# A change to a kernel

A Trainium2 kernel in Tile. Each change is traced through the code before it is run; then its result is given, and at the end why.

## The inputs

From the reference program:

~~~python
D_MODEL = 1024
BATCH = 1
SEQ = 256
DEPTH = 2
MEM_LEN = 256
EPS = 1e-6
D_FF = 2816
CONV_WIDTH = 3
CONV_CH = D_MODEL // 2
SWA_HEADS = 8
SWA_KV_HEADS = 2
SWA_HEAD_DIM = 64
WINDOW = 128
MOBA_HEADS = 8
MOBA_KV_HEADS = 4
MOBA_HEAD_DIM = D_MODEL // MOBA_HEADS
MOBA_BLOCK = 256
MOBA_TOPK = 3
MOBA_Q_CHUNK = 16
REL_BUCKETS = 32
REL_MAX_DIST = 128
REL_HEADS = SWA_HEADS
XA_HEADS = 4
XA_HEAD_DIM = 128
XA_W = XA_HEADS * XA_HEAD_DIM
N_EVEN = (DEPTH + 1) // 2
N_ODD = DEPTH // 2
SWA_Q_W = SWA_HEADS * SWA_HEAD_DIM
SWA_KV_W = SWA_KV_HEADS * SWA_HEAD_DIM
EVEN_IN = 3 * CONV_CH + SWA_Q_W + 2 * SWA_KV_W
EVEN_MIX = CONV_CH + SWA_Q_W
MOBA_Q_W = MOBA_HEADS * MOBA_HEAD_DIM
MOBA_KV_W = MOBA_KV_HEADS * MOBA_HEAD_DIM
ODD_IN = MOBA_Q_W + 2 * MOBA_KV_W
kernel_name = 'hybrid_shortconv_swa_moba_macaron'
_drawn_inputs = setup_inputs
def setup_inputs(seed: int = 0) -> dict:
    key = jax.random.key(seed)
    ks = jax.random.split(key, 32)
    f32 = jnp.float32
    def w(k, shape, fan_in):
        return jax.random.normal(k, shape, f32) * fan_in ** -0.5
    def gain(k, shape):
        return 1.0 + 0.02 * jax.random.normal(k, shape, f32)
    return {
        'x': jax.random.normal(ks[0], (BATCH, SEQ, D_MODEL), f32),
        'mem': jax.random.normal(ks[1], (BATCH, MEM_LEN, D_MODEL), f32),
        'ffn1_norm': gain(ks[2], (DEPTH, D_MODEL)),
        'ffn1_w_gate': w(ks[3], (DEPTH, D_MODEL, D_FF), D_MODEL),
        'ffn1_w_up': w(ks[4], (DEPTH, D_MODEL, D_FF), D_MODEL),
        'ffn1_w_down': w(ks[5], (DEPTH, D_FF, D_MODEL), D_FF),
        'mix_norm': gain(ks[6], (DEPTH, D_MODEL)),
        'ev_w_in': w(ks[7], (N_EVEN, D_MODEL, EVEN_IN), D_MODEL),
        'ev_conv_w': w(ks[8], (N_EVEN, CONV_WIDTH, CONV_CH), CONV_WIDTH),
        'ev_sinks': 0.5 * jax.random.normal(ks[9], (N_EVEN, SWA_HEADS), f32),
        'ev_w_out': w(ks[10], (N_EVEN, EVEN_MIX, D_MODEL), EVEN_MIX),
        'od_w_in': w(ks[11], (N_ODD, D_MODEL, ODD_IN), D_MODEL),
        'od_w_out': w(ks[12], (N_ODD, MOBA_Q_W, D_MODEL), MOBA_Q_W),
        'rel_bias': 0.2 * jax.random.normal(ks[13], (REL_BUCKETS, REL_HEADS), f32),
        'xa_norm': gain(ks[14], (DEPTH, D_MODEL)),
        'xa_w_q': w(ks[15], (DEPTH, D_MODEL, XA_W), D_MODEL),
        'xa_w_kv': w(ks[16], (DEPTH, D_MODEL, 2 * XA_W), D_MODEL),
        'xa_w_o': w(ks[17], (DEPTH, XA_W, D_MODEL), XA_W),
        'mem_norm': gain(ks[18], (D_MODEL,)),
        'ffn2_norm': gain(ks[19], (DEPTH, D_MODEL)),
        'ffn2_w_gate': w(ks[20], (DEPTH, D_MODEL, D_FF), D_MODEL),
        'ffn2_w_up': w(ks[21], (DEPTH, D_MODEL, D_FF), D_MODEL),
        'ffn2_w_down': w(ks[22], (DEPTH, D_FF, D_MODEL), D_FF),
        'final_norm': gain(ks[23], (D_MODEL,)),
    }
def setup_inputs(seed=0):
    import zlib
    import numpy as np
    out = dict(_drawn_inputs(seed))
    spreads = {}
    factors = {'ffn1_norm': 4.157,
     'ev_sinks': 5.402,
     'xa_norm': 8.0,
     'mem_norm': 8.0,
     'ffn2_norm': 6.158,
     'final_norm': 2.901}
    for name, (base, spread) in spreads.items():
        noise = np.random.default_rng([zlib.crc32(name.encode()), seed]).standard_normal(out[name].shape)
        drawn = base * np.exp(spread * noise) if base else spread * noise
        out[name] = __import__('jax').numpy.asarray(drawn.astype(out[name].dtype))
    for name, factor in factors.items():
        out[name] = (out[name] * factor).astype(out[name].dtype)
    return out
~~~

## The kernel

This version passes the check below.

~~~python
import heapq
import math
from collections import deque
from contextlib import ExitStack
from itertools import chain
import numpy as np
import concourse.bacc as bacc
import concourse.bass as bass
import concourse.tile as tile
from concourse import mybir
from concourse.bass_utils import run_bass_kernel_spmd
from concourse.masks import make_identity
F32 = mybir.dt.float32
F32R = mybir.dt.float32r
AF = mybir.ActivationFunctionType
ALU = mybir.AluOpType
AX = mybir.AxisListType
PSUM = bass.MemoryType.PSUM
DRAM = bass.MemoryType.DRAM
P = 128
D = 1024
KT = D // P
S = 256
FF = 2816
FT = FF // P
DEPTH = 2
EPS = 1e-6
NEG = -1e30
BUCKETS = 32
MAX_DIST = 128
WINDOW = 128
WARM = 8
BLK = 8
CHUNK = 16
SIDE = 4
FIRST = KT * SIDE
STEP = S + SIDE * P
NTILES = 4 * (2 * KT * FT + FT * KT) + KT * 18 + KT * KT + KT * 16 + KT * KT + 2 * (KT * 12 + 4 * KT)
NORMS = ["ffn1_norm", "mix_norm", "xa_norm", "ffn2_norm"]
VCOL = {(n, l): (i * DEPTH + l) * KT for i, n in enumerate(NORMS) for l in range(DEPTH)}
VCOL["mem_norm"] = len(NORMS) * DEPTH * KT
VCOL["conv"] = VCOL["mem_norm"] + KT
VCOL["sinks"] = VCOL["conv"] + 3 * 4
NVEC = VCOL["sinks"] + 8
class Stream:
    AHEAD_BLOCKS = 4
    AHEAD_CHUNKS = 3
    BUFS = 5
    def __init__(self, nc, scalar, vector, pool, first, src):
        self.nc, self.pool, self.first, self.src = nc, pool, first, src
        self.scalar, self.vector = scalar, vector
        self.order = []
        self.raw, self.split = {}, {}
        self.n_loaded = FIRST // BLK
        self.n_split = 0
        self.due = deque()
        self.n_due = 0
        self.fine = False
        self.part = None
        self.pin = None
    def _raw(self):
        return self.pool.tile([P, CHUNK * P], F32, name="raw", bufs=4)
    def load_first(self):
        rows = []
        for k in range(KT):
            if k % 2 == 0:
                t = self.raw[k // 2] = self._raw()
            o = k % 2 * STEP
            cuts = (0, S + P, STEP) if k == 0 else (0, STEP)
            for i, j in zip(cuts, cuts[1:]):
                (self.nc.scalar if k == 1 else self.nc.sync).dma_start(t[:, o + i:o + j], self.first[k][:, i:j])
            rows.append(t[:, o:o + S])
        return rows
    def chunk_of(self, b):
        if b * BLK < FIRST:
            return b, (S, STEP + S)
        c, o = divmod(b * BLK - FIRST, CHUNK)
        return FIRST // BLK + c, (o * P, (o + BLK // 2) * P)
    def _load_to(self, n):
        while self.n_loaded < min(n, FIRST // BLK + (NTILES - FIRST) // CHUNK):
            c = self.n_loaded
            t = self.raw[c] = self._raw()
            self.nc.sync.dma_start(t, self.src[c - FIRST // BLK])
            self.n_loaded += 1
    def _due_to(self, n):
        while self.n_due < min(n, NTILES // BLK):
            self.due.append(self.n_due)
            self.n_due += 1
    def begin(self):
        b = self.due.popleft()
        c, (left, right) = self.chunk_of(b)
        self._load_to(c + 1)
        hi = self.pool.tile([P, BLK * P], F32R, name="whi", bufs=self.BUFS)
        lo = self.pool.tile([P, BLK * P], F32R, name="wlo", bufs=self.BUFS)
        self.split[b] = (hi, lo)
        self.split.pop(b - self.BUFS, None)
        self.n_split = b + 1
        return hi, lo, self.raw[c], left, right
    def piece(self, block, i, j):
        hi, lo, raw, left, right = block
        o = left + i * P if i < BLK // 2 else right + (i - BLK // 2) * P
        src, at = raw[:, o:o + (j - i) * P], slice(i * P, j * P)
        for ins in (self.scalar.activation(hi[:, at], src, AF.Copy),
                    self.vector.tensor_tensor(lo[:, at], src, hi[:, at].bitcast(F32), op=ALU.subtract)):
            if self.pin:
                self.pin(ins)
    def step(self):
        if self.part:
            self.piece(self.part, BLK // 2, BLK)
            self.part = None
        elif self.due:
            self.part = self.begin()
            self.piece(self.part, 0, BLK // 2)
    def fill(self):
        if self.part:
            self.step()
        if not self.due:
            return
        block = self.begin()
        cuts = (0, BLK // 2, BLK) if self.fine else (0, BLK)
        for i, j in zip(cuts, cuts[1:]):
            self.piece(block, i, j)
    def flush(self):
        while self.due or self.part:
            self.fill()
    def take(self, name, layer, row, col, n=1, rows=1):
        i = len(self.order)
        for k in range(n):
            at = k % 2 * P
            self.order.append((name, layer, row, col + k * P, 1) if n == 1 else
                              (name, layer, row, col + 2 * at + k // 2, 2) if rows == 1 else
                              (name, layer, row + at, col + k // 2, 2))
        b, o = divmod(i, BLK)
        assert o + n <= BLK and n in (1, 4)
        self._load_to(self.chunk_of(b)[0] + 1 + self.AHEAD_CHUNKS)
        self._due_to(b + 1 + self.AHEAD_BLOCKS)
        while self.n_split <= b:
            self.fill()
        if self.part and self.n_split == b + 1 and o + n > BLK // 2:
            self.step()
        hi, lo = self.split[b]
        return hi[:, o * P:(o + n) * P], lo[:, o * P:(o + n) * P]
class Engine:
    def __init__(self, engine, tc, order):
        self.engine, self.tc, self.order = engine, tc, order
    def __getattr__(self, name):
        fn = getattr(self.engine, name)
        def go(*args, **kw):
            ins = fn(*args, **kw)
            return self.tc.keep_in_program_order(ins) if self.order.kept else ins
        return go
class Order:
    def __init__(self):
        self.t = 0.0
        self.tasks = []
        self.n = 0
        self.kept = False
    def after(self, delay, fn, cost):
        heapq.heappush(self.tasks, (self.t + delay, self.n, fn, cost))
        self.n += 1
    def run(self, fillers):
        fillers = deque(fillers)
        while self.tasks or fillers:
            if self.tasks and self.tasks[0][0] <= self.t:
                self._task()
                continue
            ready = fillers[0][0]() if fillers else math.inf
            if ready <= self.t or (fillers and not self.tasks):
                _, fn, cost = fillers.popleft()
                self.t = max(self.t, ready if ready < math.inf else self.t)
                self.t += cost
                fn()
            elif self.tasks and self.tasks[0][0] <= ready:
                self.t = self.tasks[0][0]
                self._task()
            else:
                self.t = ready
    def _task(self):
        _, _, fn, cost = heapq.heappop(self.tasks)
        self.t += cost
        fn()
def always():
    return 0.0
def paired(t):
    return t.rearrange("p (b a) -> p a b", b=2)
def halves(t):
    return t.rearrange("p (b a) -> p b a", b=2)
def unpaired(ps):
    return ps.rearrange("p (a b) -> p b a", b=2)
class Split:
    def __init__(self, t):
        v = t.rearrange("p (b m a) -> p b m a", b=2, m=2)
        self.v, self.hi, self.lo = v, v[:, :, 0], v[:, :, 1]
        self.both = paired(t)
        self.high, self.low = self.both[:, :P], self.both[:, P:]
def build(nc, tc, ctx, a):
    consts = ctx.enter_context(tc.tile_pool(name="consts", bufs=1))
    wpool = ctx.enter_context(tc.tile_pool(name="wpool", bufs=1))
    act = ctx.enter_context(tc.tile_pool(name="act", bufs=1))
    psum = ctx.enter_context(tc.tile_pool(name="psum", bufs=1, space=PSUM))
    dram = ctx.enter_context(tc.tile_pool(name="dram", bufs=1, space=DRAM))
    pe = Order()
    scalar, vector, tensor = nc.scalar, nc.vector, Engine(nc.tensor, tc, pe)
    def acc_tile():
        return psum.tile([P, 512], F32, name="acc", bufs=4)
    def sc_tile():
        return psum.tile([P, 512], F32, name="sc", bufs=2)
    def tr_tile():
        return psum.tile([P, 512], F32, name="tr", bufs=2)
    def w1():
        return act.tile([P, S], F32, name="w1", bufs=8)
    def w2():
        return act.tile([P, 512], F32, name="w2", bufs=6)
    def p2():
        return act.tile([P, 512], F32R, name="p2", bufs=4)
    x = consts.tile([P, KT, S], F32, name="x")
    vecs = consts.tile([P, NVEC], F32, name="vecs")
    warm = consts.tile([P, P], F32, name="warm")
    vector.memset(warm, 0.0)
    ws = Stream(nc, scalar, vector, wpool, a["w0"], a["w"])
    scalar.dma_start(vecs, a["vecs"])
    first_rows = ws.load_first()
    ws._load_to(ws.n_loaded + 1)
    ident = consts.tile([P, P], F32, name="ident")
    make_identity(nc, ident)
    mhalf = consts.tile([P, 2], F32, name="mhalf")
    nc.gpsimd.memset(mhalf, -0.5)
    scalar.activation(act.tile([P, 2], F32, name="ms", bufs=2), warm[:, :2], AF.Silu)
    pt = tr_tile()
    for _ in range(WARM):
        tensor.matmul(pt[:, :P], warm, warm, start=True, stop=True)
    def col(key, k):
        c = VCOL[key] + k
        return vecs[:, c:c + 1]
    class Normed:
        pass
    def new_normed(key, name, n_bufs, keep=False):
        n = Normed()
        n.key = key
        n.x = [None] * KT
        n.name, n.n_bufs = name, n_bufs
        n.acc = None
        n.ready = False
        n.waiting = []
        n.keep = keep
        n.gap = 0
        return n
    def normed_tile(n, k, src, stream=None):
        g = col(n.key, k)
        n.x[k] = x2 = Split(act.tile([P, 2 * S], F32R, name=n.name, bufs=n.n_bufs))
        scalar.activation(x2.hi, halves(src), AF.Copy, scale=g)
        vector.scalar_tensor_tensor(x2.lo, halves(src), g, x2.hi.bitcast(F32), op0=ALU.mult, op1=ALU.subtract)
        if stream is not None:
            squares(n, k, stream)
    def squares(n, k, stream):
        if k < KT - 2:
            if k % 2 == 0:
                return
            sq = w2()
            scalar.activation(sq, stream[:, k - 1:k + 1].rearrange("p k s -> p (k s)"), AF.Square)
            if k == 1:
                n.acc = sq
            else:
                vector.tensor_tensor(n.acc, n.acc, sq, op=ALU.add)
            if k == KT - 3:
                two, n.acc = n.acc, act.tile([P, S], F32, name="sqacc", bufs=2)
                vector.tensor_tensor(n.acc, two[:, :S], two[:, S:], op=ALU.add)
        else:
            sq = act.tile([P, S], F32, name="sq", bufs=1)
            scalar.activation(sq, stream[:, k], AF.Square)
            vector.tensor_tensor(n.acc, n.acc, sq, op=ALU.add)
    def norm_scale(n, delay=2300, unpin=False, wide=True):
        def sums():
            pt = tr_tile()
            for t in range(2):
                tensor.transpose(pt[:, t * P:(t + 1) * P], n.acc[:, t * P:(t + 1) * P], ident)
            ms = act.tile([P, 2], F32, name="ms", bufs=2)
            vector.tensor_reduce(ms, halves(pt[:, :S]), axis=AX.X, op=ALU.add)
            vector.tensor_scalar(ms, ms, 1.0 / D, EPS, op0=ALU.mult, op1=ALU.add)
            n.rcol = act.tile([P, 2], F32, name="rcolm" if n.keep else "rcol", bufs=1 if n.keep else 2)
            nc.gpsimd.tensor_tensor(n.rcol, ms, mhalf, op=ALU.pow)
            pe.after(*((2900 if n.gap else 2200, spread, 120) if wide else (1400, known, 0)))
        def spread():
            pt = tr_tile()
            for t in range(2):
                tensor.transpose(pt[:, t * P:(t + 1) * P], n.rcol[:, t:t + 1].to_broadcast([P, P]), ident)
            n.rbc = act.tile([P, S], F32, name="rbcm" if n.keep else "rbc", bufs=1 if n.keep else 2)
            scalar.activation(n.rbc, pt[:, :S], AF.Copy)
            known()
        def known():
            n.ready = True
            ws.fine = False
            if unpin:
                ws.pin = None
            for i, fn in enumerate(n.waiting):
                pe.after(i * n.gap, fn, 0) if n.gap else fn()
            n.waiting = []
        pe.after(delay, sums, 250)
    def when_scaled(n, fn):
        if n.ready:
            fn()
        else:
            n.waiting.append(fn)
    def mm(ps, w, x2, start, stop):
        tensor.matmul(ps, w[0], x2.both, start=start, stop=False)
        tensor.matmul(ps[:, :S], w[1], x2.high, start=False, stop=stop)
    def mm_narrow(ps, w, x2, start, stop):
        tensor.matmul(ps[:, :S], w[0], x2.high, start=start, stop=False)
        tensor.matmul(ps[:, :S], w[0], x2.low, start=False, stop=False)
        tensor.matmul(ps[:, :S], w[1], x2.high, start=False, stop=stop)
    def join(out, ps):
        scalar.activation(halves(out), unpaired(ps[:, S:]), AF.Copy)
        vector.tensor_tensor(halves(out), unpaired(ps[:, :S]), halves(out), op=ALU.add)
        return out
    def group(name, layer, c, n, evac, scaled=True):
        cell = []
        def part(ks):
            def go():
                if ks[0] == 0:
                    cell.append(acc_tile())
                ps = cell[0]
                for k in ks:
                    mm_narrow(ps, ws.take(name, layer, k * P, c), n.x[k], k == 0, k == KT - 1)
                if ks[-1] == KT - 1:
                    src = unpaired(ps[:, :S])
                    if not scaled:
                        evac(src)
                        return
                    if not n.ready:
                        src = halves(w1())
                        scalar.activation(src, unpaired(ps[:, :S]), AF.Copy)
                    when_scaled(n, lambda: evac(src))
            return always, go, len(ks) * 327
        return [part(range(4)), part(range(4, 8))]
    def group_tok(name, layer, c, n, evac):
        ps = []
        def part(ks):
            def go():
                if ks[0] == 0:
                    ps.extend(acc_tile() for _ in range(2))
                for k in ks:
                    wh, wl = (paired(w) for w in ws.take(name, layer, k * P, c, 4))
                    for t in range(2):
                        xh, xl = (n.x[k].v[:, t, h] for h in range(2))
                        tensor.matmul(ps[t], xh, wh, start=k == 0, stop=False)
                        tensor.matmul(ps[t], xh, wl, start=False, stop=False)
                        tensor.matmul(ps[t], xl, wh, start=False, stop=k == KT - 1)
                if ks[-1] == KT - 1:
                    when_scaled(n, lambda: evac(ps))
            return always, go, len(ks) * 1300
        return [part(range(k, k + 2)) for k in range(0, KT, 2)]
    def add_to_x(j, part, nxt):
        vector.tensor_tensor(halves(x[:, j]), part, halves(x[:, j]), op=ALU.add)
        normed_tile(nxt, j, x[:, j], x)
    def split_into(x2, src):
        scalar.activation(x2.hi, src, AF.Copy)
        vector.tensor_tensor(x2.lo, src, x2.hi.bitcast(F32), op=ALU.subtract)
        return x2
    def h_tile():
        return Split(act.tile([P, 2 * S], F32R, name="h", bufs=FT))
    def split_tile(src):
        return split_into(h_tile(), src)
    def split_all(parts):
        for hi, _, src in parts:
            scalar.activation(hi, src, AF.Copy)
        for hi, lo, src in parts:
            vector.tensor_tensor(lo, src, hi.bitcast(F32), op=ALU.subtract)
    def to_tokens(out):
        tok = dram.tile([S, D], F32, name="tok")
        to = tok.rearrange("(c i) (k p j) -> p k i c j", i=32, p=4, j=32)
        for k in range(0, KT, 2):
            t = act.tile([P, 2 * S], F32, name="q2", bufs=2)
            tc.keep_in_program_order(vector.transpose(t, x[:, k:k + 2].rearrange("p k s -> p (k s)")))
            for p in range(4):
                for i in range(2):
                    tc.keep_in_program_order(nc.gpsimd.dma_start(
                        to[p, k + i], t[32 * p:32 * p + 32, i * S:(i + 1) * S].rearrange("i (c j) -> i c j", j=32)))
        nc.gpsimd.dma_start(out, tok.rearrange("(u q) f -> q u f", u=2))
    def ffn(which, layer, n, nxt, first=False, last=False):
        h = [None] * FT
        cur = {}
        def gates():
            for f in range(SIDE):
                cur[f, 0] = (acc_tile if f < SIDE // 2 else sc_tile)()
            for k in range(KT):
                for f in range(SIDE):
                    w = ws.take(f"{which}_w_gate", layer, k * P, f * P)
                    mm(cur[f, 0], w, n.x[k], k == 0, k == KT - 1)
            for f in range(SIDE):
                cur[f, 0] = join(w1(), cur[f, 0])
            pe.kept = True
        def gate_up(f, part, ks):
            def go():
                if ks[0] == 0:
                    cur[f, part] = acc_tile()
                ps = cur[f, part]
                w = f"{which}_w_{'up' if part else 'gate'}"
                for k in ks:
                    mm(ps, ws.take(w, layer, k * P, f * P), n.x[k], k == 0, k == KT - 1)
                if ks[-1] == KT - 1:
                    cur[f, part] = join(w1(), ps)
                    if part == 1:
                        when_scaled(n, lambda: evac(f, cur[f, 0], cur[f, 1]))
                    if not n.ready:
                        ws.flush()
            return always, go, len(ks) * 327
        def evac(f, g, u):
            vector.tensor_tensor(g, g, n.rbc, op=ALU.mult)
            scalar.activation(g, g, AF.Silu)
            ws.fill()
            vector.tensor_tensor(u, g, u, op=ALU.mult)
            ws.fill()
            h[f] = split_tile(halves(u))
            ws.flush()
            if f == SIDE + 1:
                pe.kept = False
        def down(j):
            def go():
                ps = acc_tile()
                ws.fine = j == KT - 1
                for k in range(FT):
                    w = ws.take(f"{which}_w_down", layer, k * P, j * P)
                    (mm_narrow if ws.fine else mm)(ps, w, h[k], k == 0, k == FT - 1)
                t = w1()
                part = unpaired(ps[:, :S]) if ws.fine else halves(join(t, ps))
                vector.scalar_tensor_tensor(halves(t), part, 0.5, halves(n.rbc), op0=ALU.mult, op1=ALU.mult)
                add_to_x(j, halves(t), nxt)
                ws.flush()
            return always, go, FT * 327
        def down_tok():
            late = 2 * (ws.BUFS - 1)
            half_r = act.tile([P, 2], F32, name="half_r", bufs=1)
            pe.after(30000, lambda: vector.tensor_scalar(half_r, n.rcol, 0.5, None, op0=ALU.mult), 0)
            pss, got, mean = {}, {}, [EPS, EPS]
            def part(fs, *regions):
                c = regions[0][1] // 512
                def go():
                    for f in fs:
                        if (f, c) not in got:
                            got[f, c] = ws.take(f"{which}_w_down", layer, f * P, c * 512, 4)
                        for reg in regions:
                            u, c0, c1 = reg
                            if f == 0:
                                pss[reg] = (sc_tile if c == 1 and c1 - c0 == 512 else acc_tile)()[:, :c1 - c0]
                            ps = pss[reg]
                            wh, wl = (paired(w)[:, (c0 - c * 512) // 2:(c1 - c * 512) // 2] for w in got[f, c])
                            hh, hl = (h[f].v[:, u, m] for m in range(2))
                            tensor.matmul(ps, hh, wh, start=f == 0, stop=False)
                            tensor.matmul(ps, hh, wl, start=False, stop=False)
                            tensor.matmul(ps, hl, wh, start=False, stop=f == FT - 1)
                    if fs[-1] == FT - 1:
                        for u, c0, c1 in regions:
                            evac_tok(u, slice(c0, c1), pss[u, c0, c1])
                return always, go, sum(len(fs) * (c1 - c0) * 654 // 512 for _, c0, c1 in regions)
            def evac_tok(u, at, ps):
                y = xtok[:, u, at]
                vector.scalar_tensor_tensor(y, ps, half_r[:, u:u + 1], y, op0=ALU.mult, op1=ALU.add)
                ms = act.tile([P, 1], F32, name="mean", bufs=4)
                junk = w2()[:, :at.stop - at.start]
                vector.tensor_tensor_reduce(junk, y, y, 1.0 / D, mean[u], ALU.mult, ALU.add, ms)
                mean[u] = ms
                if at.stop < D:
                    nc.gpsimd.tensor_tensor(y, y, gfin[:, at], op=ALU.mult)
                    return
                r = act.tile([P, 1], F32, name="rcol", bufs=2)
                nc.gpsimd.tensor_tensor(r, ms, mhalf[:, 0:1], op=ALU.pow)
                vector.tensor_tensor(y, y, gfin[:, at], op=ALU.mult)
                out = a["out"][u * P:(u + 1) * P]
                cuts = (0, 384, 704, D)
                scalar.activation(xtok[:, u, :cuts[1]], xtok[:, u, :cuts[1]], AF.Copy, scale=r)
                scalar.dma_start(out[:, :cuts[1]], xtok[:, u, :cuts[1]])
                for i, j in zip(cuts[1:], cuts[2:]):
                    vector.tensor_scalar(xtok[:, u, i:j], xtok[:, u, i:j], r, None, op0=ALU.mult)
                    nc.sync.dma_start(out[:, i:j], xtok[:, u, i:j])
            end = range(FT - late, FT)
            right = ((0, 512, D), (1, 512, 768), (1, 768, D))
            return [part(range(i, i + 2), (0, 0, 512), (1, 0, 512)) for i in range(0, FT, 2)] + [
                part(range(FT - late), *right)] + [part(end, reg) for reg in right]
        if first:
            n.gap = 2600
            for at, ks in ((0, range(4)), (2700, (4, 5)), (5400, (6,)), (6700, (7,))):
                pe.after(FIRST * 327 + at, lambda ks=ks: [squares(n, k, x) for k in ks], 0)
        norm_scale(n, FIRST * 327 + 8900 if first else 2300, unpin=True)
        parts = (range(4), range(4, KT))
        ups = [(always, gates, FIRST * 327)] if first else []
        ups += [gate_up(f, part, ks) for f in range(FT) for part in range(2) for ks in parts
                if not (first and part == 0 and f < SIDE)]
        if last:
            xtok = act.tile([P, 2, D], F32, name="bias", bufs=1)
            gfin = act.tile([P, D], F32, name="kT", bufs=1)
            src = a["final_norm"]
            nc.sync.dma_start(gfin, bass.AP(tensor=src.tensor, offset=src.offset, ap=[[0, P], [1, D]]))
            when_scaled(n, lambda: pe.after(6000, lambda: to_tokens(xtok), 0))
        pe.run(ups + (down_tok() if last else [down(j) for j in range(KT)]))
    def small(name):
        return act.tile([P, 2], F32, name=name, bufs=4)
    def normalize(pr, spans, den):
        inv = small("inv")
        vector.reciprocal(inv, den)
        for t, (a0, a1) in enumerate(spans):
            scalar.activation(pr[:, a0:a1], pr[:, a0:a1], AF.Copy, scale=inv[:, t:t + 1])
    CAUSAL = ((0, P), (P, 3 * P))
    FULL = ((0, S), (S, 2 * S))
    def softmax(pss, bias, sink):
        pr = w2()
        neg, den = small("neg"), small("den")
        for t, (a0, a1) in enumerate(CAUSAL):
            view = halves if len(pss[t].shape) == 3 else lambda v: v
            b = bias[:, :] if t else bias[:, P:]
            vector.tensor_tensor_reduce(view(pr[:, a0:a1]), pss[t], view(b), -1.0,
                                           -NEG if sink is None else sink[1], ALU.add, ALU.min, neg[:, t:t + 1])
        for t, (a0, a1) in enumerate(CAUSAL):
            scalar.activation(pr[:, a0:a1], pr[:, a0:a1], AF.Exp, bias=neg[:, t:t + 1], scale=-1.0,
                                 accum_out=den[:, t:t + 1])
        if sink is not None:
            es = small("es")
            scalar.activation(es, neg, AF.Exp, bias=sink[0])
            ws.fill()
            vector.tensor_tensor(den, den, es, op=ALU.add)
        else:
            ws.fill()
        normalize(pr, CAUSAL, den)
        return pr
    def q2_tile():
        return Split(act.tile([P, 2 * S], F32R, name="q2", bufs=2))
    def attend_all(n, q2, k2, v2, values, done):
        state = {}
        def go_scores():
            ps = state["ps"] = sc_tile()
            for t in range(2):
                out = ps[:, t * S:(t + 1) * S]
                qh, ql = (q2.v[:, t, m] for m in range(2))
                tensor.matmul(out, qh, k2.high, start=True, stop=False)
                tensor.matmul(out, qh, k2.low, start=False, stop=False)
                tensor.matmul(out, ql, k2.high, start=False, stop=True)
            when_scaled(n, soft)
        def soft():
            ps, pr = state["ps"], w2()
            neg, den = small("neg"), small("den")
            vector.tensor_reduce(neg, ps.rearrange("p (t k) -> p t k", t=2), axis=AX.X, op=ALU.max, negate=True)
            vector.tensor_tensor(neg, neg, n.rs, op=ALU.mult)
            for t, (a0, a1) in enumerate(FULL):
                scalar.activation(halves(pr[:, a0:a1]), unpaired(ps[:, a0:a1]), AF.Exp, bias=neg[:, t:t + 1],
                                     scale=n.rs[:, t:t + 1], accum_out=den[:, t:t + 1])
            ws.step()
            inv = small("inv")
            for t, (a0, a1) in enumerate(FULL):
                r = inv[:, t:t + 1]
                vector.reciprocal(r, den[:, t:t + 1])
                if t == 0:
                    vector.tensor_scalar(pr[:, a0:a1], pr[:, a0:a1], r, None, op0=ALU.mult)
                else:
                    scalar.activation(pr[:, a0:a1], pr[:, a0:a1], AF.Copy, scale=r)
            ws.step()
            state["p"] = pr
            pe.after(4300, go_turn, 450)
        def go_turn():
            if len(turned) > 1:
                pe.after(500, go_turn, 0)
                return
            turned.append(True)
            pt, pr = tr_tile(), state["p"]
            for t in range(2):
                for u in range(2):
                    at = (2 * t + u) * P
                    tensor.transpose(pt[:, at:at + P], pr[:, t * S + u * P:t * S + (u + 1) * P], ident)
            hi, lo = p2(), p2()
            scalar.activation(hi, pt, AF.Copy)
            vector.tensor_tensor(lo, pt, hi.bitcast(F32), op=ALU.subtract)
            ws.step()
            state["pT"] = [m.rearrange("p (b u a) -> p u a b", b=2, u=2) for m in (hi, lo)]
            pe.after(2200, go_weigh, 680)
        def go_weigh():
            if values() > pe.t:
                pe.after(min(values() - pe.t, 1300), go_weigh, 0)
                return
            turned.pop()
            out = tr_tile()[:, :S]
            hi, lo = state["pT"]
            for u in range(2):
                vh, vl = v2(u)
                ins = tensor.matmul(out, vh, hi[:, u], start=u == 0, stop=False)
                if u == 0:
                    tc.keep_in_program_order(ins)
                tensor.matmul(out, vh, lo[:, u], start=False, stop=False)
                tensor.matmul(out, vl, hi[:, u], start=False, stop=u == 1)
            done(split_tile(unpaired(out)))
            ws.step()
        pe.after(1000, go_scores, 680)
    turned = []
    def weigh_two(prs, v2, store, delay):
        state = {}
        def go_turn():
            if turned:
                pe.after(400, go_turn, 0)
                return
            turned.append(True)
            first, last = tr_tile(), tr_tile()
            for s, pr in enumerate(prs):
                for to, at in ((0, 0), (1, 1)):
                    tensor.transpose(first[:, s * S + to * P:s * S + (to + 1) * P], pr[:, at * P:(at + 1) * P], ident)
            for s, pr in enumerate(prs):
                tensor.transpose(last[:, s * P:(s + 1) * P], pr[:, 2 * P:3 * P], ident)
            hi, lo, end = p2(), p2(), p2()
            scalar.activation(hi, first, AF.Copy)
            vector.tensor_tensor(lo, first, hi.bitcast(F32), op=ALU.subtract)
            end = Split(end)
            scalar.activation(end.hi, halves(last[:, :S]), AF.Copy)
            vector.tensor_tensor(end.lo, halves(last[:, :S]), end.hi.bitcast(F32), op=ALU.subtract)
            state["pT"] = (paired(hi), paired(lo)), (end.high, end.low)
            pe.after(1600, go_weigh, 1000)
        def go_weigh():
            turned.clear()
            out = tr_tile()
            for t, (ph, pl) in enumerate(state["pT"]):
                ps = out if t == 0 else out[:, S:]
                vh, vl = v2(t)
                tensor.matmul(ps, vh, ph, start=t == 0, stop=False)
                tensor.matmul(ps, vh, pl, start=False, stop=False)
                tensor.matmul(ps, vl, ph, start=False, stop=t == 1)
            store(out.rearrange("p (q s) -> p s q", s=2))
            ws.flush()
        pe.after(delay, go_turn, 700)
    def attend_causal(q, k2, bias, prs):
        def go_scores():
            q2 = split_into(q2_tile(), halves(q))
            ps = sc_tile()
            for t, (out, kh, kl) in enumerate(((ps[:, :P], k2.hi[:, 0], k2.lo[:, 0]), (ps[:, P:3 * P], k2.high, k2.low))):
                qh, ql = (q2.v[:, t, m] for m in range(2))
                tensor.matmul(out, qh, kh, start=True, stop=False)
                tensor.matmul(out, qh, kl, start=False, stop=False)
                tensor.matmul(out, ql, kh, start=False, stop=True)
            prs.append(softmax([ps[:, :P], unpaired(ps[:, P:3 * P])], bias, None))
        pe.after(1400, go_scores, 680)
    def attend_two(q, k2, v2, biases, sinks, done):
        state = {}
        def go_scores():
            q2 = split_into(q2_tile(), halves(q))
            both = [sc_tile(), sc_tile()]
            for t in range(2):
                ps = both[t][:, :(t + 1) * S]
                kh, kl = (paired(k)[:, :(t + 1) * P] for k in k2)
                qh, ql = (q2.v[:, t, m] for m in range(2))
                tensor.matmul(ps, qh, kh, start=True, stop=False)
                tensor.matmul(ps, qh, kl, start=False, stop=False)
                tensor.matmul(ps, ql, kh, start=False, stop=True)
            state["p"] = [softmax([ps[:, :(t + 1) * S].rearrange("p (k s) -> p s k", s=2)[:, s] for t, ps in enumerate(both)],
                                  biases[s], sinks[s]) for s in range(2)]
            weigh_two(state["p"], v2, store, 5600)
        def store(out):
            x2 = h_tile()
            parts = [(slice(64 * s, 64 * s + 64), out[64 * s:64 * s + 64, s]) for s in range(2)]
            split_all([(x2.hi[r], x2.lo[r], halves(src)) for r, src in parts])
            done(x2)
        pe.after(1400, go_scores, 1000)
    def out_proj(name, layer, o, nxt, early):
        n_k = len(o)
        fillers = []
        for js, cuts in ((range(0, 4), (0, *early, n_k)), (range(4, 8), (0, n_k))):
            ps = {}
            for part, j in [(range(*cut), j) for cut in zip(cuts, cuts[1:]) for j in js]:
                def ready(part=part):
                    got = [o[k] for k in part]
                    return math.inf if any(g is None for g in got) else max(g[1] for g in got)
                def go(j=j, part=part, ps=ps):
                    if part[0] == 0:
                        ps[j] = acc_tile()
                    for k in part:
                        mm_narrow(ps[j], ws.take(name, layer, k * P, j * P), o[k][0], k == 0, k == n_k - 1)
                    if part[-1] == n_k - 1:
                        add_to_x(j, unpaired(ps[j][:, :S]), nxt)
                        ws.flush()
                fillers.append((ready, go, len(part) * 327))
        return fillers
    line = dram.tile([2, 8, 384], F32, name="line")
    dists = dram.tile([2, P, 8, 384], F32, name="dists")
    def make_bias(behind):
        t = act.tile([8, 768 + BUCKETS + 1], F32, name="kT", bufs=1)
        by, tab = t[:, :768], t[:, 768:]
        nc.gpsimd.tensor_copy(tab[:, :1], behind[:8, :1])
        nc.gpsimd.dma_start(tab, a["table"])
        w, near = 384, S - BUCKETS // 2
        for col, i, j in runs():
            if i < near:
                nc.gpsimd.tensor_copy(by[:, w + i:w + j], tab[:, col:col + 1].to_broadcast([8, j - i]))
        nc.gpsimd.tensor_copy(by[:, w + near:w + S], tab[:, BUCKETS // 2:BUCKETS])
        for i, j in ((0, S - WINDOW), (w + S, w + 384)):
            nc.gpsimd.tensor_copy(by[:, i:j], tab[:, BUCKETS:].to_broadcast([8, j - i]))
        nc.gpsimd.tensor_copy(by[:, S - WINDOW:w], by[:, w + S - WINDOW:])
        nc.gpsimd.dma_start(line.rearrange("w h i -> h w i"), by.rearrange("h (w i) -> h w i", w=2))
        for i in range(2):
            nc.gpsimd.dma_start(dists[i], bass.AP(tensor=line.tensor, offset=line.offset + i * 8 * 384,
                                                  ap=[[0, P], [1, 8 * 384]]).rearrange("p (h i) -> p h i", h=8))
    def load_bias(which):
        t = act.tile([P, 8, 256], F32, name="bias", bufs=1)
        nc.gpsimd.dma_start(t, bass.AP(tensor=dists.tensor, offset=dists.offset + which * P * 8 * 384 + 127,
                                       ap=[[8 * 384 - 1, P], [384, 8], [1, 256]]))
        return t
    made = {}
    def k_groups(name, layer, c, n, k2):
        def evac(h):
            def fn(t):
                k = w1()
                vector.tensor_tensor(halves(k), t, halves(n.rbc), op=ALU.mult)
                split_into(k2[h], halves(k))
            return fn
        return [f for h in range(4) for f in group(name, layer, c + h * P, n, evac(h))]
    def v_group(name, layer, c, n, vh, vl):
        def evac(pss):
            for t, ps in enumerate(pss):
                r = n.rcol[:, t:t + 1]
                scalar.activation(vh[:, t], ps, AF.Copy, scale=r)
                vector.scalar_tensor_tensor(vl[:, t], ps, r, vh[:, t].bitcast(F32), op0=ALU.mult, op1=ALU.subtract)
        return group_tok(name, layer, c, n, evac)
    def mem_v_group(layer, half, vh, vl):
        at = slice(half * S, (half + 1) * S)
        ps = []
        def evac(t):
            r = mn.rcol[:, t:t + 1]
            scalar.activation(vh[:, t, at], ps[t], AF.Copy, scale=r)
            vector.scalar_tensor_tensor(vl[:, t, at], ps[t], r, vh[:, t, at].bitcast(F32), op0=ALU.mult, op1=ALU.subtract)
        def part(k0):
            def go():
                if k0 == 0:
                    ps.extend(acc_tile()[:, :S] for _ in range(2))
                w = [[paired(w) for w in ws.take("xa_w_kv", layer, k * P, 512 + half * S, 4, 2)] for k in (k0, k0 + 2)]
                for t in range(2):
                    for k in range(k0, k0 + 4):
                        xh, xl = (mn.x[k].v[:, t, m] for m in range(2))
                        wh, wl = (w[:, k % 2 * P:(k % 2 + 1) * P] for w in w[(k - k0) // 2])
                        tensor.matmul(ps[t], xh, wh, start=k == 0, stop=False)
                        tensor.matmul(ps[t], xh, wl, start=False, stop=False)
                        tensor.matmul(ps[t], xl, wh, start=False, stop=k == KT - 1)
                    if k0 + 4 == KT:
                        evac(t)
                if k0 + 4 == KT:
                    made[layer, half] = pe.t + 1300
            return always, go, 8 * 3 * 112
        return [part(0), part(4)]
    def collector(o, i):
        def done(t):
            o[i] = (t, pe.t + 900)
        return done
    def kv2_tiles():
        k = act.tile([P, 4 * S], F32R, name="kT", bufs=1)
        for s in range(4):
            r = slice(64 * (1 - s % 2), 64 * (1 - s % 2) + 64)
            nc.gpsimd.memset(k[r, s * S:(s + 1) * S].bitcast(F32), 0.0)
        v = act.tile([P, 2 * S], F32R, name="v", bufs=1)
        return (k[:, :2 * S], k[:, 2 * S:]), (v[:, :S], v[:, S:])
    def even_mixer(n, nxt, bias, sinks, kv2, extra):
        k2, v2 = kv2
        o = [None] * 8
        def evac_k(t):
            kT = w1()
            vector.tensor_tensor(halves(kT), t, halves(n.rbc), op=ALU.mult)
            for s in range(2):
                r, at = slice(64 * s, 64 * s + 64), slice(s * S, (s + 1) * S)
                scalar.activation(k2[0][r, at], kT[r], AF.Copy)
                vector.tensor_tensor(k2[1][r, at], kT[r], k2[0][r, at].bitcast(F32), op=ALU.subtract)
        def evac_v(t):
            vT = w1()
            vector.tensor_tensor(halves(vT), t, halves(n.rbc), op=ALU.mult)
            def go():
                pt = tr_tile()
                for i in range(2):
                    tensor.transpose(pt[:, i * P:(i + 1) * P], vT[:, i * P:(i + 1) * P], ident)
                scalar.activation(v2[0], pt[:, :S], AF.Copy)
                vector.tensor_tensor(v2[1], pt[:, :S], v2[0].bitcast(F32), op=ALU.subtract)
            pe.after(800, go, 150)
        def evac_q(i):
            def fn(t):
                q = w1()
                vector.scalar_tensor_tensor(halves(q), t, 64 ** -0.5, halves(n.rbc), op0=ALU.mult, op1=ALU.mult)
                attend_two(q, k2, lambda t: [v[:, t * P:(t + 1) * P] for v in v2], [bias[:, i], bias[:, i + 4]],
                           [[t[:, h:h + 1] for t in sinks] for h in (i, i + 4)], collector(o, 4 + i))
            return fn
        conv = {}
        def evac_c(c):
            def fn(t):
                conv[c] = act.tile([P, S], F32, name="cg", bufs=1)
                scalar.activation(halves(conv[c]), t, AF.Copy)
            return fn
        def square_scale():
            n.rsq = act.tile([P, S], F32, name="sq", bufs=1)
            scalar.activation(n.rsq, n.rbc, AF.Square)
        def evac_u(c):
            def fn(t):
                u = w1()
                vector.tensor_tensor(halves(u), t, halves(n.rsq), op=ALU.mult)
                cv = act.tile([P, S + 2], F32, name="cv", bufs=2)
                nc.gpsimd.memset(cv[:, :2], 0.0)
                nc.gpsimd.tensor_tensor(cv[:, 2:], u, conv[c], op=ALU.mult)
                conv[c] = cv
            return fn
        def evac_b(c):
            def fn(t):
                cv = conv[c]
                taps = [col("conv", j * 4 + c) for j in range(3)]
                b = w1()
                vector.tensor_tensor(halves(b), t, halves(n.rbc), op=ALU.mult)
                y = w1()
                scalar.activation(y, cv[:, :S], AF.Copy, scale=taps[0])
                vector.scalar_tensor_tensor(y, cv[:, 1:S + 1], taps[1], y, op0=ALU.mult, op1=ALU.add)
                vector.scalar_tensor_tensor(y, cv[:, 2:S + 2], taps[2], y, op0=ALU.mult, op1=ALU.add)
                vector.tensor_tensor(y, y, b, op=ALU.mult)
                collector(o, c)(split_tile(halves(y)))
                ws.flush()
            return fn
        W = "ev_w_in"
        f = group(W, 0, 2048, n, evac_k) + group(W, 0, 2176, n, evac_v)
        for i in range(4):
            f += group(W, 0, 1536 + i * P, n, evac_q(i))
        for c in range(4):
            f += group(W, 0, 512 + c * P, n, evac_c(c), scaled=False) + group(W, 0, 1024 + c * P, n, evac_u(c))
            f += group(W, 0, c * P, n, evac_b(c))
        when_scaled(n, square_scale)
        norm_scale(n)
        pe.run(f + extra + out_proj("ev_w_out", 0, o, nxt, ()))
    def odd_mixer(n, nxt, bias, extra):
        k2 = [h_tile() for _ in range(4)]
        vh, vl = (act.tile([P, 2, 512], F32R, name=name, bufs=1) for name in ("kT", "v"))
        o = [None] * 8
        prs = [[] for _ in range(4)]
        def evac_q(h):
            c, s = divmod(h, 2)
            def store(out):
                tiles = [h_tile() for _ in range(2)]
                split_all([(t.hi, t.lo, halves(out[:, i])) for i, t in enumerate(tiles)])
                for i, t in enumerate(tiles):
                    collector(o, 2 * c + i)(t)
            def fn(t):
                q = w1()
                vector.scalar_tensor_tensor(halves(q), t, 128 ** -0.5, halves(n.rbc), op0=ALU.mult, op1=ALU.mult)
                attend_causal(q, k2[c], bias[:, h], prs[c])
                if s == 1:
                    weigh_two(prs[c], lambda t: [v[:, t, c * P:(c + 1) * P] for v in (vh, vl)], store, 6600)
            return fn
        W = "od_w_in"
        f = k_groups(W, 0, 1024, n, k2) + v_group(W, 0, 1536, n, vh, vl)
        for h in range(8):
            f += group(W, 0, h * P, n, evac_q(h))
        norm_scale(n)
        pe.run(f + extra + out_proj("od_w_out", 0, o, nxt, (6,)))
    def memory(layer, n, nxt, k2):
        o = [None] * 4
        v2 = act.tile([P, 2, 2, 512], F32R, name="bias", bufs=1)
        def scale():
            n.rs = small("rs")
            vector.tensor_scalar(n.rs, n.rcol, 128 ** -0.5, None, op0=ALU.mult)
        def evac_q(h):
            def fn(t):
                at = slice(h * P, (h + 1) * P)
                attend_all(n, split_into(q2_tile(), t), k2[h], lambda u: (v2[:, 0, u, at], v2[:, 1, u, at]),
                           lambda: made.get((layer, h // 2), math.inf), collector(o, h))
                ws.step()
            return fn
        when_scaled(n, scale)
        norm_scale(n, wide=False)
        ws.pin = tc.keep_in_program_order
        f = [group("xa_w_q", layer, h * P, n, evac_q(h), scaled=False) for h in range(4)]
        v = [mem_v_group(layer, i, v2[:, 0], v2[:, 1]) for i in range(2)]
        pe.run(f[0] + f[1] + v[0] + f[2] + f[3] + v[1] + out_proj("xa_w_o", layer, o, nxt, (2, 3)))
    xn = lambda key: new_normed(key, "x", KT)
    n = xn(("ffn1_norm", 0))
    ws._due_to(ws.AHEAD_BLOCKS)
    for k in range(KT):
        normed_tile(n, k, first_rows[k])
        if k % 2 == 0:
            block = ws.begin()
        cuts = (0, 1, SIDE) if k == 0 else (0, SIDE)
        for i, j in zip(cuts, cuts[1:]):
            ws.piece(block, k % 2 * SIDE + i, k % 2 * SIDE + j)
        if k == KT // 2 - 1:
            nc.gpsimd.tensor_copy(x[:, 0, :1], block[1][:, :1].bitcast(F32))
            nc.sync.dma_start(x, a["xT"])
    ws._load_to(ws.n_loaded + 1)
    nxt = xn(("mix_norm", 0))
    early = {}
    nsinks = consts.tile([P, 8], F32, name="nsinks")
    def biases():
        vector.tensor_scalar(nsinks, vecs[:, VCOL["sinks"]:VCOL["sinks"] + 8], -1.0, None, op0=ALU.mult)
        make_bias(n.rbc)
        early["bias"] = load_bias(0)
    mn = new_normed("mem_norm", "h", FT, keep=True)
    def load_mem():
        mem = wpool.tile([P, KT, S], F32, name="raw", bufs=4)
        nc.sync.dma_start(mem, a["memT"])
        return mem
    def mem_scale():
        mem = load_mem()
        for k in range(KT):
            squares(mn, k, mem)
        norm_scale(mn, 30000)
    pe.after(30000, biases, 0)
    pe.after(60000, mem_scale, 0)
    ffn("ffn1", 0, n, nxt, first=True)
    bias, sinks = early["bias"], (vecs[:, VCOL["sinks"]:VCOL["sinks"] + 8], nsinks)
    def mem_keys(layer):
        k2 = act.tile([P, 4, 2 * S], F32R, name="k2", bufs=1)
        keys[layer] = [Split(k2[:, h]) for h in range(4)]
        pe.after(9000, lambda: [normed_tile(mn, k, m[:, k]) for m in [load_mem()] for k in range(KT)], 0)
        return k_groups("xa_w_kv", layer, 0, mn, keys[layer])
    keys = {}
    n, nxt = nxt, xn(("xa_norm", 0))
    even_mixer(n, nxt, bias, sinks, kv2_tiles(), mem_keys(0))
    n, nxt = nxt, xn(("ffn2_norm", 0))
    memory(0, n, nxt, keys[0])
    bias = load_bias(1)
    n, nxt = nxt, xn(("ffn1_norm", 1))
    ffn("ffn2", 0, n, nxt)
    n, nxt = nxt, xn(("mix_norm", 1))
    ffn("ffn1", 1, n, nxt)
    n, nxt = nxt, xn(("xa_norm", 1))
    odd_mixer(n, nxt, bias, mem_keys(1))
    n, nxt = nxt, xn(("ffn2_norm", 1))
    memory(1, n, nxt, keys[1])
    ffn("ffn2", 1, nxt, None, last=True)
    assert len(ws.order) == NTILES, (len(ws.order), NTILES)
    return ws.order
def runs():
    n = 255 - np.arange(S)
    exact = BUCKETS // 2
    nf = np.maximum(n, 1).astype(np.float32)
    large = exact + (np.log(nf / np.float32(exact)) / np.float32(math.log(MAX_DIST / exact))
                     * np.float32(BUCKETS - exact)).astype(np.int32)
    bucket = np.where(n < exact, n, np.minimum(large, BUCKETS - 1))
    cuts = [0] + [i for i in range(1, S) if bucket[i] != bucket[i - 1]] + [S]
    return [(BUCKETS - 1 - int(bucket[i]), i, j) for i, j in zip(cuts, cuts[1:])]
def tokens_last(m):
    return np.ascontiguousarray(m.reshape(S, KT, P).transpose(2, 1, 0))
def kernel(**inputs):
    inp = {k: np.asarray(v) for k, v in inputs.items()}
    nc = bacc.Bacc("TRN2", target_bir_lowering=False, num_devices=1)
    shapes = {"w0": (KT, P, STEP), "w": ((NTILES - FIRST) // CHUNK, P, CHUNK * P), "xT": (P, KT, S), "memT": (P, KT, S), "vecs": (P, NVEC), "final_norm": (1, D),
              "table": (8, BUCKETS + 1)}
    a = {k: nc.dram_tensor(f"in_{k}", s, F32, kind="ExternalInput").ap() for k, s in shapes.items()}
    a["out"] = nc.dram_tensor("out", (S, D), F32, kind="ExternalOutput").ap()
    with tile.TileContext(nc, schedule_with_timeline_sim=True) as tc, ExitStack() as ctx:
        order = build(nc, tc, ctx, a)
    heads = np.concatenate([np.r_[i * 64:i * 64 + 64, (i + 4) * 64:(i + 4) * 64 + 64] for i in range(4)])
    cols = np.r_[0:1536, 1536 + heads, 2048:2304]
    rows = np.r_[0:512, 512 + heads]
    w = {k: inp[k] for k in inp if "_w_" in k}
    w["ev_w_in"] = inp["ev_w_in"][:, :, cols]
    w["ev_w_out"] = inp["ev_w_out"][:, rows]
    xT = tokens_last(inp["x"][0])
    first = np.empty((KT, P, STEP), inp["x"].dtype)
    first[:, :, :S] = xT.transpose(1, 0, 2)
    stream = np.empty(((NTILES - FIRST) // CHUNK, P, CHUNK, P), inp["x"].dtype)
    for i, (name, layer, r, c, step) in enumerate(order):
        t = w[name][layer, r:r + P, c:c + P * step:step]
        if i < FIRST:
            o = S + i % SIDE * P
            first[i // SIDE, :, o:o + P] = t
        else:
            stream[(i - FIRST) // CHUNK, :, (i - FIRST) % CHUNK] = t
    vecs = [inp[n][l].reshape(KT, P) for n in NORMS for l in range(DEPTH)]
    vecs += [inp["mem_norm"].reshape(KT, P)]
    vecs += [inp["ev_conv_w"][0].reshape(12, P)]
    table = np.full((8, BUCKETS + 1), NEG, inp["x"].dtype)
    table[:, :BUCKETS] = inp["rel_bias"][::-1].T
    sinks = np.repeat(inp["ev_sinks"][:1], P, axis=0)
    arrays = {
        "w0": first,
        "w": stream.reshape(shapes["w"]),
        "xT": xT,
        "memT": tokens_last(inp["mem"][0]),
        "vecs": np.ascontiguousarray(np.concatenate([np.concatenate(vecs).T, sinks], axis=1)),
        "final_norm": inp["final_norm"].reshape(1, D),
        "table": table,
    }
    r = run_bass_kernel_spmd(nc, [{f"in_{k}": v for k, v in arrays.items()}], core_ids=[0])
    return r.results[0]["out"].reshape(1, S, D)
~~~

## The check

Each version is built for the chip and then run in the instruction-level simulator with its race detector on. The run must end, and the outputs must be finite and agree with the reference within bounds. A version can fail by a data race, a semaphore race, a deadlock, NaN or inf, wrong values, a read of memory that it has not written, or a refusal by the build. The simulator fills memory that was never written with NaN and refuses most reads of bytes that still belong to an earlier tile. Tile gives a tile its slot at its first write; tiles of one tag take their slots in the order in which the code first writes them, while other ready work may be reordered; a deadlock over slots is found when the kernel is built.

## Change 1, to the kernel above

~~~diff
--- before.py
+++ after.py
@@ -200,7 +200,7 @@
     psum = ctx.enter_context(tc.tile_pool(name="psum", bufs=1, space=PSUM))
     dram = ctx.enter_context(tc.tile_pool(name="dram", bufs=1, space=DRAM))
     pe = Order()
-    scalar, vector, tensor = nc.scalar, nc.vector, Engine(nc.tensor, tc, pe)
+    scalar, vector, tensor = (Engine(e, tc, pe) for e in (nc.scalar, nc.vector, nc.tensor))
     def acc_tile():
         return psum.tile([P, 512], F32, name="acc", bufs=4)
     def sc_tile():
@@ -477,7 +477,7 @@
             return [part(range(i, i + 2), (0, 0, 512), (1, 0, 512)) for i in range(0, FT, 2)] + [
                 part(range(FT - late), *right)] + [part(end, reg) for reg in right]
         if first:
-            n.gap = 2600
+            n.gap = 1300
             for at, ks in ((0, range(4)), (2700, (4, 5)), (5400, (6,)), (6700, (7,))):
                 pe.after(FIRST * 327 + at, lambda ks=ks: [squares(n, k, x) for k in ks], 0)
         norm_scale(n, FIRST * 327 + 8900 if first else 2300, unpin=True)
~~~

### Trace

1. The diff, hunk by hunk.
 - Hunk 1: `scalar` and `vector` become `Engine` wrappers sharing `pe`. Every call through them, those in `Stream` included, goes through `tc.keep_in_program_order` while `pe.kept` is true. Shapes, tags and banks keep their values.
 - Hunk 2: `n.gap` falls from 2600 to 1300. It alters the emission spacing of the waiting `evac` calls in the first `ffn`.

2. When is the wrapper active? `pe.kept = True` is the last line of `gates()`, which runs only with `first`. `pe.kept = False` runs in `evac` at `f == SIDE + 1`, i.e. f = 5. So the window runs from the end of `gates` to `evac(5)`. Before it, `scalar.dma_start`, the memset and the first splits pass through unpinned.

3. Is each wrapped call still legal? `__getattr__` fetches the same method and passes the same operands, so engine and memory rules are unaffected. `piece` uses returned instructions only if `self.pin` is set. `memory` sets that later, with `kept` false, when the wrapper returns the plain `ins`. This closes.

4. Does pinning scalar and vector conflict with slots? Program order is harmless unless a tile's first write stands in the code before the last access to the tile whose slot it needs. The tight tag in the window is `w1`, `bufs=8`. `gates` takes four: `cur[f, 0] = join(w1(), cur[f, 0])` for f = 0..3. Each is held until `evac(f)`, which multiplies it by `n.rbc`, applies Silu and reads it into u.

5. The clock of `Order.run`, by hand. At t = 0 `gates` runs with cost FIRST*327 = 32*327 = 10464, giving t = 10464. `squares` tasks cost 0. `sums` is due at 10464+8900 = 19364. The next fillers are two parts each of up 0, up 1, up 2, up 3, then gate 4, then up 4, at 4*327 = 1308 per part.
 - Parts 1 to 7 end at t = 10464+7*1308 = 19620. Up 0, up 1 and up 2 have joined, taking `w1` tiles 5, 6 and 7.
 - `sums` is now due and costs 250, so t = 19870. `n.gap` is 1300, still truthy, so `spread` is due at 19870+2900 = 22770.
 - Part 8 (up 3, second half) gives t = 21178 and takes `w1` tile 8. `n.ready` is false, so `evac(3)` joins `n.waiting` behind 0, 1 and 2.
 - Part 9 (gate 4, first half) gives t = 22486. `spread` at 22770 is not due.
 - Part 10 (gate 4, second half) gives t = 23794 and executes `cur[f, part] = join(w1(), ps)`: the ninth `w1`.
 - Only then does `spread` run, followed by `known` and the `evac(0)` task.

6. Who must free a slot for the ninth `w1`? All eight earlier tiles are gate 0..3 and up 0..3. Their remaining accesses are all in `evac(0..3)`, emitted after part 10. The ninth tile's first write is `scalar.activation(halves(out), unpaired(ps[:, S:]), AF.Copy)` in `join`, issued through the wrapper with `kept` true.
 Behind it in scalar's program order stand `scalar.activation(n.rbc, pt[:, :S], AF.Copy)` in `spread` and `scalar.activation(g, g, AF.Silu)` in `evac(0)`. The first must precede any multiply by `n.rbc`, and the second is itself an access to tile 1.

7. Can another path break the circle? On vector, `join`'s `tensor_tensor` for gate 4 is likewise ahead of `vector.tensor_tensor(g, g, n.rbc, op=ALU.mult)`, and it reads what the blocked scalar copy writes. No `w1` tile is released by an unpinned engine: the gpsimd `pow` in `sums` touches only `rcol`. The circle is join(gate 4) → slot of a `w1` → `evac(0)` → `n.rbc` copy → scalar order → join(gate 4).

8. Why did the earlier version get through the same code? Scalar and vector were plain there, so the `rbc` copy and `evac(0)` could be scheduled ahead of the waiting join. Tensor was pinned, yet `spread`'s transposes follow only gate 4's matmuls, which need an `acc` bank and no `w1`. The freedom that released the slot is what hunk 1 removes.

9. Does hunk 2 matter? The spacing of `evac(0..3)` takes effect in `known`, after part 10. With 1300 or 2600 the ninth `w1` is still written first in program order, so the gap neither causes nor cures the circle.

10. Remaining places: `w2` in `squares` serves pairs for k = 1, 3 and 5, three tiles against six slots, so no block arises there. Outside the window the wrappers change nothing. The body of `keep_in_program_order` is not printed; its name and its use on tensor give the per-engine order relied on here.

11. Weighing: the circle follows from fixed emission order and eight `w1` slots, so it holds on every schedule and is met while the kernel is being built, before any value is computed. The forecast is a deadlock over slots.

Verdict before the run: it deadlocks (chance of passing: 4 in 100).

### Result

The version deadlocked.

~~~text
DeadlockException: Deadlock detected!
Tile cv_2844 (needed by I-2845, InstMemset from kernel.py::792) is waiting for a slot of tag 'cv' (without tag= or offset=, a tile's tag is its name) of pool 'act' (bufs=2); all of that tag's slots are held by cv_2626, cv_2738.
Tile w1_405 (needed by I-406, InstActivation from kernel.py::149) is waiting for a slot of tag 'w1' (without tag= or offset=, a tile's tag is its name) of pool 'act' (bufs=8); all of that tag's slots are held by w1_234, w1_237, w1_240, w1_243, w1_274, w1_315, w1_344, w1_379.
Tile raw_613 (needed by I-614, InstDMACopy from kernel.py::83) is waiting for a slot of tag 'raw' (without tag= or offset=, a tile's tag is its name) of pool 'wpool' (bufs=4); all of that tag's slots are held by raw_323, raw_387, raw_466, raw_557.
If the tiles on a line above must be live at the same time, raise bufs= for their tag or give some of them another tag.
  line 939, in kernel: with tile.TileContext(nc, schedule_with_timeline_sim=True) as tc, ExitStack() as ctx:
~~~

## Trying a fix

Steps 5 to 7 found it: `w1_405` is the ninth `w1`, its eight holders are gates and ups 0 to 3, and I-406 is `join`'s copy. The `raw` and `cv` waits follow. `spread` and `evac(0)` must be emitted before that join.

~~~diff
--- before.py
+++ after.py
@@ -280,5 +280,5 @@
             n.rcol = act.tile([P, 2], F32, name="rcolm" if n.keep else "rcol", bufs=1 if n.keep else 2)
             nc.gpsimd.tensor_tensor(n.rcol, ms, mhalf, op=ALU.pow)
-            pe.after(*((2900 if n.gap else 2200, spread, 120) if wide else (1400, known, 0)))
+            pe.after(*((2200, spread, 120) if wide else (1400, known, 0)))
         def spread():
             pt = tr_tile()
~~~

`spread` falls due at 19870+2200 = 22070, so it runs after part 9 at 22486; `evac(0)` follows at 22606, before gate 4's join, and frees two `w1` slots. `evac(1)` precedes the tenth. Pinning and the gap of 1300 stay, and no SBUF is added, where a ninth buffer would press a nearly full memory. In the window, splits of weights also follow their slots' last matmuls. The remaining risk is an unprinted ordering detail. Chance of passing: 87 in 100.

The patched version passed the check.

The pass confirms that emitting `spread` before part 10 cures the circle, and that the `raw` and `cv` waits needed no mending of their own; it was not run on a chip. Both hunks of the change stay. Given up is the longer wait of 2900 before `spread`: its pinned transposes now stand ahead of gate 4's second half and can hold those matmuls back. That a ninth `w1` buffer would not fit was not tested.

## Why change 1 failed

The rule, slots at first write in code order, is stated with the check. Where an engine's order is kept, the work that frees a slot, and what that work needs, must not stand on that engine behind the write that needs the slot, or behind work that waits for that write.

The original kernel has the same clock here, but its plain scalar and vector work could be reordered past the join, so the `n.rbc` copy and `evac(0)` could go first.

On a chip. The build stops while the instructions are being ordered, so no program exists and nothing reaches a chip.

The trace in hindsight. Steps 4 to 7 decided it, and their times hold when recounted.

Step 7 has one false clause: the gpsimd `pow` "touches only `rcol`". The line also reads `ms` and `mhalf`; none is a `w1`, so the circle stands.

Step 9's claim that the gap does not cause the circle fits: the patched version keeps 1300 and passes. Step 10 admits that the body of `keep_in_program_order` is not printed; the deadlock, and the pass once the emission order alone was altered, speak for a kept order. The trace did not foresee the `raw` and `cv` lines.

To carry over. When a change pins more engines to program order, replay the emission clock. For each tile beyond its tag's `bufs`, check that the work that releases an earlier slot, and what that release itself needs, as `n.rbc` here, does not stand on a pinned engine behind the tile's first write or behind work that waits for that write.
